# A change to a kernel

A Trainium2 kernel in raw Bass. Each change is traced through the code before it is run; then its result is given, and at the end why.

## The inputs

From the reference program:

~~~python
D_MODEL = 1024
BATCH = 1
SEQ = 256
DEPTH = 1
CONV_DIM = 512
CONV_WIDTH = 31
GLA_HEADS = 4
GLA_DK = 128
GLA_DV = 256
GLA_LOWRANK = 16
GLA_TAU = 16.0
GLA_CHUNK = 64
QK_DIM = GLA_HEADS * GLA_DK
V_DIM = GLA_HEADS * GLA_DV
N_BRANCH = 2
N_GROUPS = 4
EXPERTS_PER_GROUP = 8
N_EXPERTS = N_GROUPS * EXPERTS_PER_GROUP
TOP_K = 2
D_EXPERT = 512
EPS = 1e-6
N_MOD = 6
IN_SIZES = (2 * CONV_DIM, QK_DIM, QK_DIM, V_DIM, V_DIM, GLA_LOWRANK, N_BRANCH * D_MODEL)
IN_DIM = 2 * CONV_DIM + 2 * QK_DIM + 2 * V_DIM + GLA_LOWRANK + N_BRANCH * D_MODEL
ATTN_GROUPS = ((128, 1), (512, 4), (2048, 16))
N_ATTN_GROUPS = len(ATTN_GROUPS)
HEADS_PER_GROUP = 6
ATTN_HEADS = N_ATTN_GROUPS * HEADS_PER_GROUP
HEAD_DIM = 64
ATTN_WIDTH = ATTN_HEADS * HEAD_DIM
ATTN_OUT_WIDTH = HEADS_PER_GROUP * HEAD_DIM
REL_BUCKETS = 32
REL_MAX_DISTANCE = 2048
POOL_WINDOWS = (2, 4, 8, 16)
POOL_WIDTH = D_MODEL
POOL_GROUP = POOL_WIDTH // len(POOL_WINDOWS)
SSD_INNER = D_MODEL
SSD_HEAD_DIM = 64
def setup_inputs(seed=0):
    out = dict(first_inputs(seed))
    for name, value in second_inputs(seed + 1).items():
        if name != "x":
            out[name + "_2"] = value
    return out
def setup_inputs(seed=0):
    import zlib
    import numpy as np
    out = dict(_drawn_inputs(seed))
    spreads = {}
    factors = {'g_norm1': 3.339,
     'b_dw': 8.0,
     'g_conv_ln': 6.402,
     'b_conv_ln': 8.0,
     'b_conv_pw': 8.0,
     'b_a2': 8.0,
     'g_gla_norm': 6.684,
     'g_norm2': 2.878,
     'b_router_g': 8.0,
     'b_router_e': 8.0,
     'rel_bias_2': 7.733,
     'ln1_g_2': 3.582,
     'b_gate_2': 8.0,
     'ssd_conv_b_2': 4.74,
     'ssd_norm_w_2': 6.52,
     'ln2_g_2': 4.694,
     'ffn_conv_b_2': 4.837,
     'final_g_2': 25.873,
     'ssd_d_2': 49.206}
    for name, (base, spread) in spreads.items():
        noise = np.random.default_rng([zlib.crc32(name.encode()), seed]).standard_normal(out[name].shape)
        drawn = base * np.exp(spread * noise) if base else spread * noise
        out[name] = __import__('jax').numpy.asarray(drawn.astype(out[name].dtype))
    for name, factor in factors.items():
        out[name] = (out[name] * factor).astype(out[name].dtype)
    return out
~~~

## The kernel

This version passes the check below. Parts that the changes do not touch are left out, as marked.

~~~python
from contextlib import ExitStack
import concourse.bass as bass
from concourse import mybir
import numpy as np
F32 = mybir.dt.float32
F32R = mybir.dt.float32r
U32 = mybir.dt.uint32
ALU = mybir.AluOpType
ACT = mybir.ActivationFunctionType
AX = mybir.AxisListType.X
P = 128
S = 256
D = 1024
KT = D // P
NE = 32
NS = 3
SLOT = 2048
NU = 4
UNIT = 1024
WIDE = 4096
LEVELS = (32, 16, 8, 4, 2, 1)
WINDOWS = (2, 4, 8, 16)
IN1 = dict(a=0, gt=512, q=1024, k=1536, v=2048, r=3072, a1=4096, gates=4112)
IN2 = dict(q=0, k=1152, v=2304, pool=3456, z=4480, xbc=5504, dt=7040, gates=7056)
COLS = [("g_norm1", 8), ("g_norm2", 8), ("g_final", 8), ("c", 8), ("b_ada", 48), ("b_ada_f", 16),
        ("w_dw", 124), ("b_dw", 4), ("g_conv_ln", 4), ("b_conv_ln", 4), ("b_conv_pw", 8), ("g_gla_norm", 8),
        ("ln1_g_2", 8), ("b_gate_2", 24), ("pool_scale_2", 8), ("ssd_conv_w_2", 48), ("ssd_conv_b_2", 12),
        ("ssd_d_2", 8), ("ssd_norm_w_2", 8), ("ln2_g_2", 8), ("ffn_conv_w_2", 132), ("ffn_conv_b_2", 44),
        ("final_g_2", 8), ("router_b", 1), ("dt_bias", 16), ("a_log", 16), ("eps", 1), ("rtab", 18), ("w_a2", 512),
        ("w_a1", 128), ("w_dt", 128), ("w_r", 288)]
CONSTS = [("ident", 128), ("ones", 128), ("sel", 6), ("u128", 128), ("before", 128), ("invcnt", 4 * 256), ("iota", 64), ("down4", 4)]
CONSTS1 = [("u64", 128), ("masks", 7 * 128), ("oh", 3 * 384)]
CAP = 32
def spans(table):
    at, out = 0, {}
    for name, n in table:
        out[name] = (at, n)
        at += n
    return out, at
COL_AT, NCOLS = spans(COLS)
CONST_AT, NCONST = spans(CONSTS + CONSTS1)
NCONST0 = spans(CONSTS)[1]
CONSTS_FIRST = CONST_AT["u128"][0]
COLS_FIRST = COL_AT["w_a2"][0]
NCONST1 = spans(CONSTS1[:2])[1]
def constants():
    c = np.zeros((P, NCONST), np.float32)
    def put(name, v):
        at, n = CONST_AT[name]
        c[:v.shape[0], at:at + n] = v
    i = np.arange(P)
    put("ident", np.eye(P))
    put("ones", np.ones((P, P)))
    le = i[:, None] <= i[None, :]
    same = i[:, None] // 64 == i[None, :] // 64
    put("u64", (le & same) / 16.0)
    put("u128", le * 1.0)
    ms = []
    for m in LEVELS:
        blk = i[:, None] // (2 * m) == i[None, :] // (2 * m)
        ms.append(blk & (i[:, None] % (2 * m) < m) & (i[None, :] % (2 * m) >= m))
    ms.append(i[:, None] == i[None, :])
    put("masks", np.concatenate(ms, 1) * 1.0)
    t = np.arange(S) + 1
    put("invcnt", np.broadcast_to(np.concatenate([1.0 / np.minimum(t, w) for w in WINDOWS]), (P, 4 * S)))
    dist = 255 - np.arange(384)
    nf = np.maximum(dist, 1).astype(np.float32)
    large = 16 + (np.log(nf / np.float32(16)) / np.float32(np.log(2048 / 16)) * np.float32(16)).astype(np.int32)
    bucket = np.where(dist < 16, np.maximum(dist, 0), np.minimum(large, 31))
    oh = np.zeros((33, 3, 384))
    for g, (w, dil) in enumerate(((128, 1), (512, 4), (2048, 16))):
        ok = (dist >= 0) & (dist <= w) & (dist % dil == 0)
        oh[bucket[ok], g, np.arange(384)[ok]] = 1.0
        oh[32, g, ~ok] = -1e30
# ... lines 75 to 81 stand in the diff
    def __init__(self, name):
        self.name, self.sem, self.at, self.count = name, None, {}, 0
    def up(self, label=None, by=1):
        self.count += by
        self.at[label] = self.count
        return self.sem, by
    def __getitem__(self, label):
        return self.sem, self.at.get(label, 1)
    def now(self):
        return self.sem, self.count
class Blank:
    def skip(self, *a, **k):
        return self
    matmul = transpose = activation = tensor_tensor = tensor_scalar = scalar_tensor_tensor = skip
    tensor_copy = reciprocal = memset = dma_start = wait_ge = then_inc = reduce_max = reduce_sum = skip
    copy_predicated = max = max_index = alloc_register = reg_load = If_ne = skip
    def __enter__(self):
        return self
    def __exit__(self, *a):
        return None
class Piece:
    def __init__(self, n, name, i, width):
        self.n, self.name, self.i, self.width = n, name, i, width
        self.slot = None
def build(nc, T, out, scratch):
    ctx = ExitStack()
    with ctx:
        signals = []
        def signal(name):
            signals.append(Signal(name))
            return signals[-1]
        ARENA = 40870
        FINE = 12288
        arena = ctx.enter_context(nc.sbuf_tensor("arena", [P, ARENA], F32))
        with nc.sbuf_tensor("fine1", [P, FINE], F32R) as fine1:
            pass
        with nc.sbuf_tensor("above", [P, FINE], F32) as above:
            pass
        fine2 = ctx.enter_context(nc.sbuf_tensor("fine2", [P, FINE], F32R))
        idxb = ctx.enter_context(nc.sbuf_tensor("idxb", [P, 17], U32))
        banks = [ctx.enter_context(nc.psum_tensor(f"bank{i}", [P, 512], F32)) for i in range(8)]
        def shaped(v, *shape):
            names = "abcd"[:len(shape)]
            return v.rearrange(f"p ({' '.join(names)}) -> p {' '.join(names)}", **dict(zip(names, shape)))
        def flat(v):
            names = "abcd"[:len(v.shape) - 1]
            return v.rearrange(f"p {' '.join(names)} -> p ({' '.join(names)})")
        top = [0]
        def buf(n, *shape, at=None):
            if at is None:
                at = top[0]
                top[0] += n
            assert at + n <= ARENA, (at, n)
            v = arena[:, at:at + n]
            return shaped(v, *shape) if shape else v
        def repeat(v, n):
            return v.rearrange("p (o m) -> p o m", o=1).to_broadcast([P, n, v.shape[1]])
        def spread(v, n):
            return v.rearrange("p (m o) -> p m o", o=1).to_broadcast([P, v.shape[1], n])
        ring = [buf(SLOT) for _ in range(NS)]
        xbase = top[0]
        xT = buf(2048, 2, 1024)
        consts = buf(NCONST0)
        cols = buf(NCOLS)
        def col(name, i=0, n=1):
            at = COL_AT[name][0] + i
            return cols[:, at:at + n]
        h = buf(2048, 8, 256)
        u = buf(2048, 8, 256)
        mod = buf(64)
        am = buf(24)
        bias_row = buf(36)
        rstd_of = buf(2)
        perm = buf(16, 2, 8)
        aacc_at = top[0]
        aacc = buf(1024, 2, 512)
        base = top[0]
        sq = shaped(flat(xT), 8, 256)
        consts1_at = top[0]
        consts1 = buf(NCONST1)
# ... lines 162 to 204 left out
        ident, ones, u128, before = (const(n) for n in ("ident", "ones", "u128", "before"))
        invcnt = shaped(const("invcnt"), 4, 256)
        iota = const("iota")
# ... lines 208 to 223 left out
        rank = buf(64, 2, 32)
        slotn = buf(64, 2, 32)
        combO = buf(64, 2, 32)
        cnt = buf(2)
        uT_at = top[0]
        uT = buf(2048, 2, 1024)
        hot = buf(2 * 32 * CAP, 2, 32, CAP)
# ... lines 231 to 271 left out
        py = shaped(flat(p0)[:, 0:2048], 8, 256)
# ... lines 273 to 378 left out
        route, gathered, hid_v, expert_v, general_v, moe_h = (signal(n) for n in (
# ... lines 380 to 438 left out
        def tensor_program(e):
# ... lines 440 to 616 left out
            for li in range(7):
# ... lines 618 to 635 left out
                if li == 4:
                    ada_sums(10)
                    bank = misc(route, "bias")
# ... lines 639 to 716 left out
            bank = misc(route, "bias row")
            e.wait_ge(*route["bias"])
# ... lines 719 to 732 left out
            raw = misc(route, "columns")
# ... lines 734 to 745 left out
            e.wait_ge(*route["wr"])
# ... lines 747 to 763 left out
            bank = take(1, route, "count")
            spin(4, bank)
            e.wait_ge(*route["mask"])
# ... lines 767 to 779 left out
            e.wait_ge(*route["hot", 0])
# ... lines 781 to 783 left out
            for quad in range(8):
                i = quad % 2
                if quad == 4:
                    e.wait_ge(*route["flag"])
                    reg = e.alloc_register()
                    e.reg_load(reg, idxb[0:1, 16:17])
                for wn in range(2):
                    bank = take(wn, (silu_a, hid_v)[wn], quad)
                    for th in range(2):
                        slots = []
                        for pair in range(2):
                            s, slot, n = wide_of(quad, 4 * wn + 2 * th + pair)
                            e.wait_ge(*wide_in[s][n])
                            slots.append(slot)
                        if wn == 0:
                            if quad == 0 and th == 1:
                                gather_tokens(0, (1,))
                            e.wait_ge(*gathered[quad, th, 0])
                        for k in range(4):
                            if wn == 0 and k:
                                e.wait_ge(*gathered[(quad, th, k) if k < 3 else (quad, th)])
                            for x in range(4):
                                ins = e.matmul(bank[32 * x:32 * x + 32, :], xg[:, i, 4 * th + k, 32 * x:32 * x + 32],
                                               slots[x // 2][:, x % 2, k, :], start=th == 0 and k == 0, stop=th == 1 and k == 3,
                                               skip_group_check=True)
                        ins.then_inc(*up_made.up((quad, 4 * wn + 2 * th + 1)))
                if quad == 0:
                    ada_to_mod(2, bank=4)
                    e.wait_ge(*route["hot"])
                if quad < 7:
                    gather_tokens(quad + 1)
                bank = take(0, send_out, quad)
                e.wait_ge(*expert_v["send", quad])
                for tc in range(2):
                    ins = e.transpose(bank[:, tc * P:tc * P + P], sendw[:, i, tc, :], ident)
                ins.then_inc(*send_turned.up(quad))
                bank = take(1, hidT_out, quad)
                for j in range(4):
                    ins = e.transpose(bank[:, j * P:j * P + P], hid[:, j * P:j * P + P], ident)
                ins.then_inc(*hid_turned.up(quad))
                ob = [take(2 + n, (expert_a, expert_v)[n], ("ye", quad)) for n in range(2)]
                e.wait_ge(*hidT_out[quad])
                if quad == 7:
                    for k in range(4):
                        s, _, n = wide_of(quad, 8 + k)
                        slot = shaped(wides[s], 4, 1024)
                        spin(3, banks[1])
                        e.wait_ge(*wide_in[s][n])
                        for c in range(2):
                            for x in range(4):
                                ins = e.matmul(ob[c][32 * x:32 * x + 32, :], hidT[:, i, k, 32 * x:32 * x + 32],
                                               slot[:, x, 512 * c:512 * c + 512], start=k == 0, stop=k == 3, skip_group_check=True)
                        ins.then_inc(*down_made.up((quad, k)))
                for th in range(2 if quad < 7 else 0):
                    slots = []
                    for pair in range(2):
                        s, slot, n = wide_of(quad, 8 + 2 * th + pair)
                        e.wait_ge(*wide_in[s][n])
                        slots.append(slot)
                    for k in range(2):
                        for c in range(2):
                            for x in range(4):
                                ins = e.matmul(ob[c][32 * x:32 * x + 32, :], hidT[:, i, 2 * th + k, 32 * x:32 * x + 32],
                                               slots[x // 2][:, x % 2, k, 512 * c:512 * c + 512], start=th == k == 0,
                                               stop=th == k == 1, skip_group_check=True)
                    ins.then_inc(*down_made.up((quad, 2 * th + 1)))
                e.wait_ge(*send_out[quad])
                for m in range(8):
                    if quad == 0 and m % 2 == 0:
                        take(4 + m // 2, moe_h, m + 1)
                    if m == 0:
                        e.wait_ge(*expert_a["ye", quad])
                    if m == 4:
                        e.wait_ge(*expert_v["ye", quad])
                    if quad == m == 0:
                        e.wait_ge(*mod_out[2])
                    ins = e.matmul(banks[4 + m // 2][:, (m % 2) * 256:(m % 2) * 256 + 256], ye[:, i, m * P:m * P + P],
                                   sendT[:, i, :], start=quad == 0 and m % 2 == 0, stop=quad == 7, skip_group_check=True)
                    if quad == 7 and m % 2 and m < 7:
                        ins.then_inc(*sent.up(("end", m)))
                ins.then_inc(*sent.up(quad))
            with e.If_ne(reg, 0):
                for tc in range(2):
                    ins = as_row(banks[0][:, 256 + tc * P:256 + tc * P + P], tc)
                ins.then_inc(*general_t.up("row"))
                e.wait_ge(*route["combO"])
                for tc in range(2):
                    ins = e.transpose(banks[0][0:32, tc * P:tc * P + P], combO[:, tc, :], ident)
                ins.then_inc(*general_t.up("combT"))
                e.wait_ge(*general_v["combT"])
                for e0 in range(0, NE, 2):
                    bank = banks[1 + e0 // 2 % 3]
                    if e0 >= 6:
                        e.wait_ge(*general_v["combB", e0 - 6])
                    for j in range(2):
                        ins = e.matmul(bank[:, j * 256:j * 256 + 256], ident[0:32, e0 + j:e0 + j + 1].to_broadcast([32, P]),
                                       combT[0:32, :], start=True, stop=True)
                    ins.then_inc(*general_t.up(("combB", e0)))
                e.wait_ge(*general_v["combB", NE - 2])
                e.wait_ge(*general_v["u"])
                for x in range(NE):
                    hb = x % 2
                    for wn in range(2):
                        s, slot, n = general_of(x, wn)
                        e.wait_ge(*general_in[s][n])
                    slots = [general_of(x, wn)[1] for wn in range(3)]
                    for g in range(2):
                        for wn in range(2):
                            bank = banks[2 * g + wn]
                            if x:
                                e.wait_ge(*(general_a["silu", x - 1, g] if wn == 0 else general_v["mul", x - 1, g]))
                            for j in range(2):
                                m = 2 * g + j
                                for k in range(KT):
                                    ins = e.matmul(bank[:, j * 256:j * 256 + 256], slots[wn][:, k, m * P:m * P + P], u[:, k, :],
                                                   start=k == 0, stop=k == KT - 1)
                            ins.then_inc(*general_t.up(("up", x, g, wn)))
                    s, slot, n = general_of(x, 2)
                    e.wait_ge(*general_in[s][n])
                    e.wait_ge(*general_v["hid", x, 1])
                    for m in range(8):
                        for k in range(4):
                            ins = e.matmul(banks[4 + m // 2][:, (m % 2) * 256:(m % 2) * 256 + 256], slots[2][:, k, m * P:m * P + P],
                                           hidG[:, hb, k, :], start=False, stop=x == NE - 1 and k == 3, skip_group_check=True)
                    ins.then_inc(*general_t.up(("down", x)))
                e.wait_ge(*general_t["down", NE - 1])
                e.wait_ge(*general_v["hid", NE - 1, 1])
                e.wait_ge(*general_a["silu", NE - 1, 1])
            state["misc"] = (3, 4, 5)
            advance("q2", 1)
            norm(2)
            norm_row(2)
            spin(6)
            norm(3, u)
            norm_row(3)
            spin(2)
            advance("q2", 4)
            advance("k2", 5)
            bank = misc(out_a, "v8")
            e.wait_ge(*ring_in[load_at["v8"] % NS]["v8"])
            e.wait_ge(*scaled_v[3, 7])
            for tc in range(2):
                for k in range(KT):
                    ins = e.matmul(bank[:, tc * P:tc * P + P], u[:, k, tc * P:tc * P + P], w_v8[:, k, :], start=k == 0,
                                   stop=k == KT - 1)
                if tc == 1:
                    ins.then_inc(*late.up("v8"))
                advance("v2", 1)
            bank = misc(dtx_v, "in")
            for tc in range(2):
                for k in range(KT):
                    ins = e.matmul(bank[:, 16 * tc:16 * tc + 16], u[:, k, tc * P:tc * P + P], wdt[:, k, :], start=k == 0,
                                   stop=k == KT - 1)
                if tc == 1:
                    ins.then_inc(*late.up("dt"))
                advance("v2", 1)
            flush()
            def make_scores(n):
                ic, hh = heads[n]
                nk = P * (ic + 1)
                if n == 0:
                    e.wait_ge(*out_a["q2", 4])
                    e.wait_ge(*out_v["k2", 4])
                for gs in ((0, 1), (2,)):
                    bank = misc(biased, (n, gs[0]))
                    for g in gs:
                        hd = 6 * g + hh
                        r0 = 64 * (hd % 2)
# ... lines 952 to 1151 left out
        def vector_program(e):
# ... lines 1153 to 1155 left out
            def ts(o, a, s_1, f1, s_2=None, f2=None):
                if f2 is None:
                    return e.tensor_scalar(o, a, s_1, None, f1)
                return e.tensor_scalar(o, a, s_1, s_2, f1, f2)
# ... lines 1160 to 1178 left out
            def move_out(p):
# ... lines 1180 to 1216 left out
                elif p.name == "up":
# ... lines 1218 to 1221 left out
                    for j, m in enumerate(ms):
                        ins = ts(cv[i][:, j, :], pads[i][:, j, 0:256], col("ffn_conv_w_2", 3 * m), ALU.mult, col("ffn_conv_b_2", m),
# ... lines 1224 to 1298 left out
            def scale(k):
                if k % 4 == 0:
                    e.wait_ge(*normed[0, k // 4])
                ts(u[:, k, :], sq[:, k, :], am[:, k:k + 1], ALU.mult, mod[:, k:k + 1], ALU.add).then_inc(*scaled_v.up((0, k)))
# ... lines 1303 to 1369 left out
            def conv_taps():
                e.wait_ge(*out_v["a", 1])
                e.wait_ge(*fills["zp"])
                for m in range(4):
                    ts(cacc[:, m, :], zp[:, m, 0:256], col("w_dw", m * 31), ALU.mult, col("b_dw", m), ALU.add).then_inc(
# ... lines 1375 to 1385 left out
            for li in range(7):
# ... lines 1387 to 1432 left out
                if li == 4:
                    e.wait_ge(*router["bias"])
                    rb = col("router_b")[0:36, :]
                    tt(rb, bank_of(route, "bias")[0:36, 0:1], rb, ALU.add).then_inc(*route.up("bias"))
                    tt(wr, wr, spread(am[:, 8:16], 36), ALU.mult).then_inc(*route.up("wr"))
# ... lines 1438 to 1440 left out
            ts(mu, bank_of(lnorm_v, "mu")[:, 0:256], 1.0 / 512, ALU.mult).then_inc(*lnorm_v.up("mu"))
# ... lines 1442 to 1447 left out
            for tc in range(2):
                for j in range(2):
                    ins = ts(on[:, tc, j * 256:j * 256 + 256], bank_of(o_norm, (tc, 0))[:, j * 256:j * 256 + 256],
# ... lines 1451 to 1480 left out
            e.tensor_copy(bias_row, bank_of(route, "bias row")[:, 0:36]).then_inc(*route.up("bias row"))
            advance("gla_o", 3)
            advance("w_out", 1)
            x_low("merged1", gates, 0)
            flush(2)
            x_low("merged1", gates, 1)
            advance("w_out", 3)
            flush()
            e.wait_ge(*out_v["w_out", 3])
            add_squares(3)
            e.wait_ge(*rstd_a[1])
            e.reciprocal(rstd_of, rstd_of).then_inc(*normed.up((1, "r")))
            def step(ins, label=None):
                ins.then_inc(*route.up(label))
                e.wait_ge(*route.now())
            def over(v, *shape):
                if len(shape) == 1:
                    return v.to_broadcast([P, 2, *shape])
                return v.rearrange("p t (x o) -> p t x o", o=1).to_broadcast([P, 2, *shape])
            def under(v, n):
                return v.rearrange("p t (o m) -> p t o m", o=1).to_broadcast([P, 2, n, v.shape[2]])
            def groups(v):
                return v.rearrange("p t (g e) -> p t g e", g=4)
            e.wait_ge(*consts_late[0])
            e.wait_ge(*router["columns"])
            e.wait_ge(*normed[1, "r"])
            e.wait_ge(*route["bias row"])
            raw = bank_of(route, "columns")
            logits = shaped(lgc[:, 0:72], 2, 36)
            stt(logits[:, 0, :], raw[:, 0:36], rstd_of[:, 0:1], bias_row, ALU.mult, ALU.add).then_inc(*route.up())
            step(stt(logits[:, 1, :], raw[:, 36:72], rstd_of[:, 1:2], bias_row, ALU.mult, ALU.add), "columns")
            l4, le = logits[:, :, 0:4], logits[:, :, 4:36]
            step(e.reduce_max(gm[:, :, 0], l4, AX))
            tt(ex, l4, over(gm, 4), ALU.subtract).then_inc(*route.up("ex"))
            step(tt(oh4, l4, over(gm, 4), ALU.is_equal))
            step(tt(t4, oh4, repeat(down4, 2), ALU.mult))
            step(e.reduce_max(mx[:, :, 0], t4, AX))
            step(tt(oh4, t4, over(mx, 4), ALU.is_equal))
            step(tt(groups(tmp), groups(le), over(oh4, 4, 8), ALU.mult), "logits")
            step(e.reduce_sum(sel8, tmp.rearrange("p t (g e) -> p t e g", g=4), AX))
            e.max(m8[:, 0, :], sel8[:, 0, :]).then_inc(*route.up())
            step(e.max(m8[:, 1, :], sel8[:, 1, :]))
            for tc in range(2):
                ins = e.max_index(idxb[:, 8 * tc:8 * tc + 8], m8[:, tc, :], sel8[:, tc, :]).then_inc(*route.up("best"))
            tt(ws[:, :, 0:1], m8[:, :, 1:2], m8[:, :, 0:1], ALU.subtract).then_inc(*route.up("gap"))
            e.wait_ge(*route["best"])
            step(e.tensor_copy(oi, shaped(idxb[:, 0:16], 2, 8)[:, :, 0:2]))
            tt(o1, repeat(iota[:, 0:8], 2), over(oi[:, :, 0:1], 8), ALU.is_equal).then_inc(*route.up())
            step(tt(o2, repeat(iota[:, 0:8], 2), over(oi[:, :, 1:2], 8), ALU.is_equal))
            step(tt(om, o1, o2, ALU.add))
            tt(groups(mask), over(oh4, 4, 8), under(om, 4), ALU.mult).then_inc(*route.up("mask"))
            e.wait_ge(*router["ranks"])
            e.wait_ge(*route["mask"])
            ranks = bank_of(route, "count")
            step(stt(slotn, shaped(ranks[:, 0:64], 2, 32), 1.0, mask, ALU.add, ALU.mult))
            def hot_of(e0, n):
                at = iota[:, 1:CAP + 1].rearrange("p (o x c) -> p o x c", o=1, x=1).to_broadcast([P, 2, n, CAP])
                return tt(hot[:, :, e0:e0 + n, :], over(slotn[:, :, e0:e0 + n], n, CAP), at, ALU.is_equal)
            hot_of(0, 4).then_inc(*route.up(("hot", 0)))
            def gather_tokens(quad):
                i = quad % 2
                for g in range(2):
                    e.wait_ge(*gather[quad, g])
                    if quad > 1 and g == 0:
                        e.wait_ge(*up_made[quad - 2, 7])
                    for j in range(4):
                        k = 4 * g + j
                        ts(xg[:, i, k, :], bank_of(gathered, (quad, g))[:, j * P:j * P + P], perm[:, 0, k:k + 1], ALU.mult,
                           perm[:, 1, k:k + 1], ALU.add).then_inc(*gathered.up((quad, g, j) if j < 3 else (quad, g)))
            e.wait_ge(*perm_in[0])
            gather_tokens(0)
            hot_of(4, 28).then_inc(*route.up("hot"))
            e.wait_ge(*route_a["ex"])
            e.reciprocal(wg, wg).then_inc(*route.up())
            e.wait_ge(*route_a["gap"])
            step(ts(ws[:, :, 2:3], ws[:, :, 1:2], 1.0, ALU.add))
            step(e.reciprocal(ws[:, :, 3:4], ws[:, :, 2:3]))
            step(tt(ws[:, :, 4:5], ws[:, :, 3:4], wg, ALU.mult))
            tt(o1, o1, over(ws[:, :, 4:5], 8), ALU.mult).then_inc(*route.up())
            step(tt(ws[:, :, 5:6], ws[:, :, 4:5], ws[:, :, 1:2], ALU.mult))
            step(tt(o2, o2, over(ws[:, :, 5:6], 8), ALU.mult))
            step(tt(o1, o1, o2, ALU.add))
            step(tt(groups(comb), over(oh4, 4, 8), under(o1, 4), ALU.mult), "comb")
# ... lines 1564 to 1571 stand in the diff
                if quad == 4:
                    e.wait_ge(*route["flag"])
                    reg = e.alloc_register()
                    e.reg_load(reg, idxb[0:1, 16:17])
                e.wait_ge(*silu_a[quad])
                e.wait_ge(*up_made[quad, 7])
                if quad:
                    e.wait_ge(*hid_turned[quad - 1])
                tt(hid.rearrange("p (t a) -> p a t", t=4), shaped(s1, P, 4), shaped(banks[1][:, :], P, 4), ALU.mult).then_inc(
                    *hid_v.up(quad))
                if quad == 0:
                    mod_of(2)
                    gain(2, "g_final", 56)
                if quad < 7:
                    gather_tokens(quad + 1)
                if quad > 1:
                    e.wait_ge(*send_turned[quad - 2])
                tt(sendw[:, i, :, :].rearrange("p t (e c) -> p t e c", e=4), hot[:, :, 4 * quad:4 * quad + 4, :],
                   comb[:, :, 4 * quad:4 * quad + 4].rearrange("p t (e o) -> p t e o", o=1).to_broadcast([P, 2, 4, CAP]),
                   ALU.mult).then_inc(*expert_v.up(("send", quad)))
                e.wait_ge(*down_made[quad, 3])
                if quad > 1:
                    e.wait_ge(*sent[quad - 2])
                e.tensor_copy(ye[:, i, 512:1024], banks[3][:, :]).then_inc(*expert_v.up(("ye", quad)))
            with e.If_ne(reg, 0):
                e.wait_ge(*sent[7])
                e.wait_ge(*general_t["row"])
                for g in range(2):
                    tt(u[:, 4 * g:4 * g + 4, :], repeat(banks[0][:, 256:512], 4), h[:, 4 * g:4 * g + 4, :], ALU.mult).then_inc(
                        *general_v.up(("u", g)))
                for k in range(KT):
                    e.wait_ge(*general_v["u", k // 4])
                    ts(u[:, k, :], u[:, k, :], am[:, 8 + k:9 + k], ALU.mult, mod[:, 24 + k:25 + k], ALU.add).then_inc(*general_v.up("u"))
                e.wait_ge(*general_t["combT"])
                e.tensor_copy(combT[0:32, :], banks[0][0:32, 0:256]).then_inc(*general_v.up("combT"))
                for e0 in range(0, NE, 2):
                    e.wait_ge(*general_t["combB", e0])
                    e.tensor_copy(combB[:, e0:e0 + 2, :], shaped(banks[1 + e0 // 2 % 3][:, :], 2, 256)).then_inc(
                        *general_v.up(("combB", e0)))
                e.wait_ge(*general_v["combB", NE - 2])
                for x in range(NE):
                    hb = x % 2
                    for g in range(2):
                        e.wait_ge(*general_a["silu", x, g])
                        e.wait_ge(*general_t["up", x, g, 1])
                        if x > 1:
                            e.wait_ge(*general_t["down", x - 2])
                        hv = hidG[:, hb, 2 * g:2 * g + 2, :]
                        tt(hv, shaped(sG[:, g, :], 2, 256), shaped(banks[2 * g + 1][:, :], 2, 256), ALU.mult).then_inc(
                            *general_v.up(("mul", x, g)))
                        e.wait_ge(*general_v["mul", x, g])
                        tt(hv, hv, combB[:, x:x + 1, :].to_broadcast([P, 2, 256]), ALU.mult).then_inc(*general_v.up(("hid", x, g)))
                e.wait_ge(*general_t["down", NE - 1])
                e.wait_ge(*general_v["hid", NE - 1, 1])
            e.wait_ge(*mod_out["am2"])
            for m in range(8):
                e.wait_ge(*sent[("end", m | 1) if m < 6 else 7])
                o = banks[4 + m // 2][:, (m % 2) * 256:(m % 2) * 256 + 256]
                stt(h[:, m, :], o, mod[:, 40 + m:41 + m], h[:, m, :], ALU.mult, ALU.add).then_inc(*moe_h.up(m))
            e.wait_ge(*moe_h[7])
            norm_apply(2, h)
            for k in range(KT):
                if k % 4 == 0:
                    e.wait_ge(*normed[2, k // 4])
                ts(h[:, k, :], sq[:, k, :], am[:, 16 + k:17 + k], ALU.mult, mod[:, 48 + k:49 + k], ALU.add).then_inc(*scaled_v.up((2, k)))
            advance("q2", 1)
            e.wait_ge(*scaled_v[2, 7])
            norm_apply(3, h)
            norm_split(3, "u2", lambda k: col("ln1_g_2", k))
            advance("q2", 4)
            for k in range(KT):
                ts(u[:, k, :], sq[:, k, :], col("ln1_g_2", k), ALU.mult).then_inc(*scaled_v.up((3, k)))
            advance("k2", 5)
            advance("v2", 4)
            flush()
            e.wait_ge(*late["dt"])
            tt(shaped(dtx, 2, 16), shaped(bank_of(dtx_v, "in")[:, 0:32], 2, 16), repeat(col("dt_bias", 0, 16), 2), ALU.add).then_inc(
                *dtx_v.up("in"))
            def soften(n):
                ic, hh = heads[n]
# ... lines 1652 to 1666 left out
                ts(mx, mx, -1.0, ALU.mult).then_inc(*soft_v.up(("max", n)))
# ... lines 1668 to 1747 left out
            for b in range(3):
                for m in range(4 * b, 4 * b + 4):
                    ts(xc[:, m, :], xb[:, m, 0:256], col("ssd_conv_w_2", 4 * m), ALU.mult, col("ssd_conv_b_2", m), ALU.add).then_inc(
# ... lines 1751 to 1770 left out
            def decayed(n):
# ... lines 1772 to 1785 left out
                for j in range(4):
                    ins = ts(Lb[:, j * P:j * P + P], bank[:, j * P:j * P + P],
# ... lines 1788 to 1891 left out
        def scalar_program(e):
# ... lines 1893 to 2111 left out
            e.wait_ge(*route["ex"])
# ... lines 2113 to 2115 left out
            e.wait_ge(*route["gap"])
            act(ws[:, :, 1:2], ws[:, :, 0:1], ACT.Exp).then_inc(*route_a.up("gap"))
            for quad in range(8):
                i = quad % 2
                if quad == 4:
                    e.wait_ge(*route["flag"])
                    reg = e.alloc_register()
                    e.reg_load(reg, idxb[0:1, 16:17])
# ... lines 2124 to 2135 left out
            with e.If_ne(reg, 0):
                e.wait_ge(*sent[7])
                for x in range(NE):
                    for g in range(2):
                        e.wait_ge(*general_t["up", x, g, 0])
                        if x:
                            e.wait_ge(*general_v["mul", x - 1, g])
                        act(sG[:, g, :], banks[2 * g][:, :], ACT.Silu).then_inc(*general_a.up(("silu", x, g)))
                e.wait_ge(*general_t["down", NE - 1])
                e.wait_ge(*general_v["hid", NE - 1, 1])
# ... lines 2146 to 2324 left out
        def sync_program(e):
# ... lines 2326 to 2430 left out
            for quad in range(8):
                if quad == 4:
                    e.wait_ge(*route["flag"])
                    reg = e.alloc_register()
                    e.reg_load(reg, idxb[0:1, 16:17])
# ... lines 2436 to 2492 left out
def lay_columns(inputs):
# ... lines 2494 to 2497 left out
    def pad(v):
        return np.concatenate([v, np.zeros((P - v.shape[0], v.shape[1]), np.float32)])
    def tiles(v):
        return v.reshape(-1, P, v.shape[1]).transpose(1, 0, 2).reshape(P, -1)
    def rows(v):
        return np.broadcast_to(v.reshape(1, -1), (P, v.size))
    a = {k: np.asarray(v) for k, v in inputs.items()}
    parts = {
        "w_dw": taps(a["w_dw"][0]), "ssd_conv_w_2": taps(a["ssd_conv_w_2"][0]),
        "ffn_conv_w_2": taps(a["ffn_conv_w_2"][0]),
        "ssd_d_2": fcol(np.repeat(a["ssd_d_2"][0], 64)),
        "router_b": pad(np.concatenate([a["b_router_g"][0], a["b_router_e"][0]]).reshape(-1, 1)),
        "dt_bias": rows(a["ssd_dt_bias_2"][0]), "a_log": rows(a["ssd_a_log_2"][0]),
        "eps": np.full((P, 1), 1e-6, np.float32),
        "rtab": pad(np.concatenate([a["rel_bias_2"], np.ones((1, 18), np.float32)])),
        "w_a2": pad(np.concatenate([a["w_a2"][0], a["b_a2"]])),
        "w_a1": tiles(a["w_in"][0][:, IN1["a1"]:IN1["a1"] + 16]),
        "w_dt": tiles(a["w_in_2"][0][:, IN2["dt"]:IN2["dt"] + 16]),
        "w_r": tiles(np.concatenate([a["w_router_g"][0], a["w_router_e"][0]], 1)),
# ... lines 2517 to 2522 left out
    return np.ascontiguousarray(np.concatenate(out, 1).astype(np.float32, copy=False))
def kernel(**inputs):
# ... lines 2525 to 2527 left out
    arrays = {n: np.ascontiguousarray(np.asarray(inputs[n])) for n in DIRECT}
    arrays["cols"] = lay_columns(inputs)
    arrays["consts"] = constants()
    arrays["final_row"] = np.ascontiguousarray(np.broadcast_to(np.asarray(inputs["final_g_2"]).reshape(1, D), (P, D)))
# ... lines 2532 to 2540 left out
~~~

## The check

Each version is built for the chip and then run in the instruction-level simulator with its race detector on. The run must end, and the outputs must be finite and agree with the reference within bounds. A version can fail by a data race, a semaphore race, a deadlock, NaN or inf, wrong values, a read of memory that it has not written, or a refusal by the build. The simulator fills memory that was never written with NaN and refuses most reads of bytes that still belong to an earlier tile.

## Change 1, to the kernel above

~~~diff
--- before.py
+++ after.py
@@ -75,7 +75,7 @@
     put("oh", oh.reshape(33, -1))
     put("before", (i[:, None] < i[None, :]) * 1.0)
     put("sel", (i[:, None] % 32 == np.arange(6)[None, :]) * 1.0)
-    put("iota", np.broadcast_to(np.arange(64), (P, 64)))
+    put("iota", np.broadcast_to(np.where(np.arange(64) < 9, np.arange(64), -7), (P, 64)))
     put("down4", np.broadcast_to(4 - np.arange(4), (P, 4)))
     return c
 class Signal:
@@ -1564,8 +1564,8 @@
             step(e.tensor_copy(rank, shaped(ranks[:, 0:64], 2, 32)))
             e.wait_ge(*router["count"])
             step(e.reduce_max(cnt[:, 0:1], ranks[:, 64:96], AX), "count")
-            ts(idxb[:, 16:17], cnt[:, 0:1], CAP + 0.5, ALU.is_gt).then_inc(*route.up("flag"))
-            step(ts(combO, rank, CAP - 0.5, ALU.is_gt))
+            ts(idxb[:, 16:17], cnt[:, 0:1], 8.5, ALU.is_gt).then_inc(*route.up("flag"))
+            step(ts(combO, rank, 7.5, ALU.is_gt))
             step(tt(combO, combO, comb, ALU.mult), "combO")
             for quad in range(8):
                 i = quad % 2
~~~

### Trace

1. The hunks, in order.
   - `put("iota", ...)`: columns 0..8 keep 0..8, and columns 9..63 become -7. It touches the constant only; its shape stays [P, 64].
   - `ts(idxb[:, 16:17], cnt[:, 0:1], 8.5, ALU.is_gt)`: the flag threshold falls from 32.5 to 8.5. It touches idxb column 16 and `route["flag"]`.
   - `ts(combO, rank, 7.5, ALU.is_gt)`: the overflow threshold falls from 31.5 to 7.5. Increments are unchanged.

2. Are the other iota reads still right? `o1` and `o2` read `iota[:, 0:8]`, which is 0..7 and unchanged. `hot_of` reads `iota[:, 1:CAP + 1]`, now 1..8 and then twenty-four times -7. Any reader in omitted lines cannot be judged.

3. Can -7 match a slot number? `slotn = (ranks + 1.0) * mask` is 0 for an unselected pair and at least 1 for a selected one. Rank 0 gives 1 and matches column 0; rank 7 gives 8 and matches column 7; rank 8 gives 9 and matches nothing. Slots 8..31 stay zero in `hot`, so `sendw = hot * comb` is zero there. `xg` still gets the finite shift `perm[:, 1, k:k+1]` in those slots, as an empty slot did before.

4. Does the overflow set complement the sent set? Rank 7 gives 7 > 7.5 false, so it is sent. Rank 8 gives true, so `combO` holds its weight after `tt(combO, combO, comb, ALU.mult)`; unselected pairs have comb 0. A largest count of 8 leaves the flag 0, and 9 makes it 1. No pair is lost or counted twice.

5. Which branch runs? 256 tokens with two experts each make 512 pairs over 32 experts, a mean of 16. Some expert has at least 16, so the flag is 1 and every `If_ne(reg, 0)` is taken. The general path is therefore what must be right. Each printed register load stands behind `e.wait_ge(*route["flag"])`.

6. Entry to the branch on TensorE. `as_row` writes bank 0 columns 256..511 after `send_out[7]` was waited on, so bank 0 is free. Then come `general_t.up("row")`, a wait on `route["combO"]` (raised before quad 0), and transposes into `banks[0][0:32, 0:256]`.

7. Does VectorE overlap those transposes? It waits for `general_t["row"]` and reads `banks[0][:, 256:512]`. Nothing holds TensorE between "row" and the transposes, so both may be in bank 0, partitions 0..31, at once. The bytes are disjoint, so no value is overwritten. The Trainium skill's PSUM page says a TensorE write and a VectorE access to one bank and quadrant collide even at disjoint columns. That stays an open hazard. The router shows a similar shape: VectorE reads `ranks[:, 0:64]` after `router["ranks"]` and `ranks[:, 64:96]` of the same bank only after `router["count"]`. Whether TensorE is held between those two lies in omitted lines, so this is weak evidence only.

8. combB: e0 = 0, 2, 4 use banks 1, 2, 3; e0 = 6 returns to bank 1 behind `general_v["combB", 0]`; e0 = 30 uses bank 1 behind combB 24. Banks 2 and 3 were drained through `expert_a["ye", 7]` and `expert_v["ye", 7]`, and bank 1 through `hidT_out[7]`.

9. Expert loop. At x = 0, banks 0..3 are free through `general_v["combB", NE - 2]`, and u is ready through `general_v["u"]`, whose label holds its eighth increment. At x = 1, g = 0, bank 0 waits for silu(0,0) and bank 1 for mul(0,0). At x = 31 the waits name x = 30. `sG` is guarded by `mul, x - 1`, and `hidG[hb]` by `down, x - 2`. The second multiply waits for `mul, x, g`, and down waits for `hid, x, 1`. TensorE never needs a later event to emit an earlier one, so no printed cycle forms.

10. Does accumulation survive? Down matmuls use `start=False` on banks 4..7, whose columns quad 0 to 7 wrote. The PSUM page says the written bits stay set until the next `first_mm`, and stop clears nothing, so they add. VectorE reads the result only after `general_t["down", NE - 1]`.

11. Values: u becomes h times the row, times `am[8+k]`, plus `mod[24+k]`, before h changes. This agrees with the router's use of `am[:, 8:16]`. The sync loads and the placement of hidG, combB and sG are omitted and cannot be judged.

12. Weighing: the cut at 8 is consistent in all three places, and the branch it forces is ordered byte for byte in the printed lines. The riskiest new access is the bank 0 row read beside the combT transposes; its bytes are closed by `e.wait_ge(*general_t["row"])`, its bank is not. A pass is forecast, with a bank conflict the likeliest failure.

Verdict before the run: it passes the check (chance of passing: 64 in 100).

### Result

The version failed with a data race.

~~~text
PsumBankConflict: PSUM bank conflict (core 0): DVE READ(bank0) and the earlier PE WRITE(bank0) both use PSUM bank 0, partitions 0-31, and nothing orders them: the earlier instruction is PE instruction #2986 and engine DVE is only synchronized with PE instructions through #2984.
Prior Instruction I-8608 :  PE Matmult out=[dt.float32@bank0_set+128:[[512, 32], [1, 128]]] in=[dt.float32@arena_set+8192:[[40870, 128], [1, 128]], dt.float32@arena_set+17528:[[40870, 128], [1, 32]]] start_tensor_calc=True stop_tensor_calc=True is_transpose=True tile_size=(128, 32) tile_position=(0, 0)  update:S[general_products]++1
Current Instruction I-3309 : DVE TensorTensor wait:S[general_products]>=1 out=[dt.float32@arena_set+13514:[[40870, 128], [1, 1024]]] in=[dt.float32@bank0_set+256:[[512, 128], [0, 4], [1, 256]], dt.float32@arena_set+11466:[[40870, 128], [1, 1024]]] op=AluOpType.mult  update:S[general_by_vector]++1
~~~

## Trying a fix

Step 7 found this fault. I-3309 is VectorE's g = 0 multiply, reading bank 0 from column 256 behind `general_t["row"]`, PE #2984. I-8608, PE #2986, is the tc = 1 combT transpose. VectorE must wait for `general_t["combT"]`, which also counts "row".

~~~diff
--- before.py
+++ after.py
@@ -1596,5 +1596,5 @@
             with e.If_ne(reg, 0):
                 e.wait_ge(*sent[7])
-                e.wait_ge(*general_t["row"])
+                e.wait_ge(*general_t["combT"])
                 for g in range(2):
                     tt(u[:, 4 * g:4 * g + 4, :], repeat(banks[0][:, 256:512], 4), h[:, 4 * g:4 * g + 4, :], ALU.mult).then_inc(
~~~

Both bank 0 reads now follow the last combT transpose, and TensorE returns to bank 0 only after `general_v["combB", NE - 2]` and `general_v["u"]`. No cycle forms: the transposes need only `route["combO"]`, raised before quad 0. Space and counts stay as they were. The remaining risk is a second fault later in the forced branch, likely in the omitted sync loads or buffer placement; the printed expert loop is ordered by bank. Chance of passing: 82 in 100.

The patched version passed the check.

The run confirms that the new wait closes the bank 0 conflict and that no second fault appears; the patched version was not run on a chip. The patch cures the fault. The try's "must" is too strict: TensorE could instead wait for `general_v["u", 1]` before the transposes. The patch gives up the overlap of VectorE's row multiplies with the combT transposes, and makes the later `e.wait_ge(*general_t["combT"])` before the copy redundant. No part of the change is lost.

## Why change 1 failed

The deciding rule is on the Trainium skill's PSUM page: accesses are guarded by bank and quadrant, not by address. A chip would be harmed where the two accesses overlap in time: the page gives `PSUM_COLLISION`, status 1004, and wrong data for colliding reads.

The same lines stand in the kernel before the change. The 32.5 threshold likely kept the branch untaken there; no printed count shows it.

The trace in hindsight. Step 7 found the fault and step 12 discounted it. Step 7's bank and quadrant rule settles the matter: two engines, one bank, partitions 0-31, no edge. It then added, as weak evidence, the router's `ranks[:, 0:64]` and `ranks[:, 64:96]`, whose TensorE side it admitted it could not see. An analogy with unknown ordering could not weaken a fully printed pair.

Step 12 ranked the conflict below a pass because "its bytes are closed", though the page cited in step 7 makes disjoint bytes irrelevant. Its phrase "ordered byte for byte" measured the wrong thing.

Step 5 had already shown that the branch is taken, so the fault was reachable on this input. Printed code sufficed: after `general_t.up("row")` the only wait before the transposes is `route["combO"]`, raised before quad 0. The recounts in steps 3, 8 and 9 hold.

To carry over. When a changed threshold turns on a branch that was likely skipped, check each PSUM bank in it by bank and quadrant: where a semaphore releases an access on another engine while the producer still has accesses to that bank and quadrant to make, one side must wait for the other, even at disjoint columns.
